# A change to a kernel

A Trainium2 kernel in Tile. Each change is traced through the code before it is run; then its result is given, and at the end why.

## The inputs

From the reference program:

~~~python
D_MODEL = 2048
BATCH = 1
SEQ = 256
DEPTH = 1
DEC_BATCH = 1
DEC_SEQ = 32
PAST_LEN = 128
CHUNK = 64
Q_BLOCK = 128
N_MEM = 256
EPS = 1e-6
NEG_INF = -1e30
GLA_HEADS = 4
GLA_DK = 128
GLA_DV = 256
GLA_GATE_RANK = 16
GLA_GATE_NORM = 16.0
DIFF_HEADS = 4
DIFF_DH = 64
DIFF_DV = 128
MEM_HEADS = 4
MEM_DH = 128
REL_BUCKETS = 32
REL_MAX_DIST = 128
D_FF = 5504
GLA_QK = GLA_HEADS * GLA_DK
GLA_V = GLA_HEADS * GLA_DV
DIFF_QK = DIFF_HEADS * 2 * DIFF_DH
DIFF_V = DIFF_HEADS * DIFF_DV
MEM_W = MEM_HEADS * MEM_DH
MIX_WIDTH = GLA_V + DIFF_V + MEM_W
SPLITS = (GLA_QK, GLA_QK, GLA_V, GLA_V, GLA_GATE_RANK, DIFF_QK, DIFF_QK, DIFF_V, MEM_W)
IN_WIDTH = GLA_QK * 2 + GLA_V * 2 + GLA_GATE_RANK + DIFF_QK * 2 + DIFF_V + MEM_W
kernel_name = 'hybrid_gla_diffattn_memory_macaron_step'
_first_inputs = setup_inputs
_narrow_inputs = setup_inputs
~~~

## The kernel

This version passes the check below. Parts that the changes do not touch are left out, as marked.

~~~python
import math
from collections import deque
from contextlib import ExitStack
import concourse.bass as bass
import concourse.tile as tile
from concourse import mybir
from concourse.masks import make_identity
from concourse._compat import with_exitstack
F32 = mybir.dt.float32
F32R = mybir.dt.float32r
I32 = mybir.dt.int32
AF = mybir.ActivationFunctionType
ALU = mybir.AluOpType
AX = mybir.AxisListType
PSUM = bass.MemoryType.PSUM
DRAM = bass.MemoryType.DRAM
P = 128
NT = 288
D = 2048
# ... lines 20 to 24 left out
TT = ((0, 128), (128, 128), (256, 32))
ACT_SET = "natural_log_exp_and_others"
C_GQ, C_GK, C_GV, C_GR, C_GLR, C_DQ, C_DK, C_DV, C_MQ = 0, 512, 1024, 2048, 3072, 3088, 3600, 4112, 4624
# ... lines 28 to 39 left out
):
    nc = tc.nc
    pe, dve, act, sp = nc.tensor, nc.vector, nc.scalar, nc.sync
    def pool(name, bufs=1, **kw):
        return ctx.enter_context(tc.tile_pool(name=name, bufs=bufs, **kw))
    const = pool("const")
    wsp = pool("wsp", 5)
    wrp = pool("wrp", 3)
    c4p = pool("c4p", 6)
    sqp = pool("sqp", 2)
    smp = pool("smp", 14)
    psm = pool("psm", 2, space=PSUM)
    ps1 = pool("ps1", 2, space=PSUM)
    ps2 = pool("ps2", 1, space=PSUM)
    dram = pool("dram", 1, space=DRAM)
    def c4(name):
        return c4p.tile([P, 1024], F32, tag="c4", name=name)
    def s1(name):
        return ps1.tile([P, 512], F32, tag="s1", name=name)
    def s2(name):
        return ps2.tile([P, 2, 512], F32, tag="s2", name=name)
    def sm(name):
        return smp.tile([P, 32], F32, tag="sm", name=name)
    def sq2(name):
        return sqp.tile([P, 2, NT], F32, tag="sq", name=name)
    def mm(out, lhsT, rhs, start=True, stop=True):
        pe.matmul(out, lhsT, rhs, start=start, stop=stop)
    def tr(out, in_):
        k = in_.shape[0]
        pe.transpose(out, in_, ident[:k, :k])
    def tt(out, a, b, op):
        dve.tensor_tensor(out, a, b, op=op)
    def mul(out, a, b):
        dve.tensor_tensor(out, a, b, op=ALU.mult)
    def ts(out, a, s):
        dve.tensor_scalar(out, a, s, None, op0=ALU.mult)
    def stt(out, a, s, b, op0, op1):
        dve.scalar_tensor_tensor(out, a, s, b, op0=op0, op1=op1)
    def split(hi, lo, src):
        act.copy(hi, src)
        tt(lo, src, hi.bitcast(F32), ALU.subtract)
    def gscale(out, src, g):
        act.activation(out, src, AF.Copy, scale=g)
    def gsplit(hi, lo, src, g):
        gscale(hi, src, g)
        stt(lo, src, g, hi.bitcast(F32), ALU.mult, ALU.subtract)
# ... lines 86 to 88 left out
    def add_group(w, r0, nks, cols, nc_):
        for nk in nks:
            chunks.append((w, r0, nk, cols, nc_))
# ... lines 92 to 95 left out
    def add_ffn(wi, wo):
        F = NF * P
        for a, b in HALVES:
            f = a
            while f < b:
                if f + 1 < b:
                    add_group(wi, 0, [4] * 4, [f * P], 256)
                    add_group(wi, 0, [4] * 4, [F + f * P], 256)
                    f += 2
                else:
                    add_group(wi, 0, [4] * 4, [f * P, F + f * P], 128)
# ... lines 107 to 114 stand in the diff
    add_ffn(w_ffn1_in[0], w_ffn1_out[0])
    for kind, c0, g in MIX:
        if kind == "glr":
            add_group(w_in[0], 0, [16], [c0], 16)
        else:
            add_group(w_in[0], 0, [4] * 4, [c0 + g * 256], 256)
# ... lines 121 to 125 left out
    nxt = [0, 0, 0]
    def load_chunk(i):
        w, r0, nk, cols, nc_ = chunks[i]
        t = wsp.tile([P, 1024], F32, tag="ws", name=f"ws{i}")
        n = nc_ * len(cols)
        v = t[:, :nk * n].rearrange("p (k c) -> p k c", c=n)
        for j, c0 in enumerate(cols):
            sp.dma_start(v[:, :, j * nc_:(j + 1) * nc_],
                         w[r0:r0 + nk * P, c0:c0 + nc_].rearrange("(k p) c -> p k c", p=P))
# ... lines 135 to 143 left out
    def loads_to(i):
        while nxt[0] <= min(i, len(chunks) - 1):
            load_chunk(nxt[0])
            nxt[0] += 1
    def splits_to(i):
        while nxt[1] <= min(i, len(chunks) - 1):
            split_chunk(nxt[1])
            nxt[1] += 1
    def consume():
        i = nxt[2]
        nxt[2] += 1
# ... lines 155 to 157 left out
    class Thread:
        def __init__(self, lag):
            self.q, self.lag, self.ready = deque(), lag, 0
        def add(self, fn, mark=None, lag=None, delay=1):
            if not self.q:
                self.ready = max(self.ready, nxt[2] + delay)
            self.q.append((fn, mark, self.lag if lag is None else lag))
        def step(self):
            fn, mark, lag = self.q.popleft()
            fn()
# ... lines 168 to 191 stand in the diff
            t.step()
    def gemm(nchunk, xs, nblk=2):
        ps = psm.tile([P, 2, 512], F32, tag="m", name=f"m{nxt[2]}")
        k = 0
        for ci in range(nchunk):
            nk, (wh, wl) = consume()
            for part in range(2):
                for b in range(nblk):
                    cs = slice(b * P, (b + 1) * P)
                    o = ps[:, b, :NT]
                    for j in range(nk):
                        xh, xl = xs(k + j)
                        if part == 0:
                            mm(o, wh[:, j, cs], xh, ci == 0 and j == 0, False)
                            mm(o, wh[:, j, cs], xl, False, False)
                        else:
                            mm(o, wl[:, j, cs], xh, False, ci == nchunk - 1 and j == nk - 1)
            k += nk
            if ci < nchunk - 1:
                side()
        return ps
    fstack = [None]
    def open_ffn():
        st = ExitStack()
        fstack[0] = (st, st.enter_context(tc.tile_pool(name=f"h{nxt[2]}", bufs=1)),
                     st.enter_context(tc.tile_pool(name=f"ft{nxt[2]}", bufs=1)))
# ... lines 218 to 222 left out
    sp.dma_start(gmem, mem_norm.rearrange("o (r c) -> (o r) c", c=P))
    mems = []
    for j, n in enumerate((1, 3, 4, 4)):
        t = c4(f"mem{j}").rearrange("p (m c) -> p m c", c=512)
        src = mem_prompt[0, :, j * 512:(j + 1) * 512].rearrange("(m p) c -> p m c", p=P)
        if j == 0:
            sp.dma_start(t[:, :, :256], src[:, :, :256])
            loads_to(0)
            sp.dma_start(t[:, :, 256:], src[:, :, 256:])
        else:
# ... lines 233 to 238 stand in the diff
    exp_tables()
    ident = const.tile([P, P], F32, name="ident")
    make_identity(nc, ident)
    ones = const.tile([P, P], F32, name="ones")
    dve.memset(ones, 1.0)
    x_res = const.tile([P, KB, NT], F32, name="x_res")
    uh = const.tile([P, KB, NT], F32R, name="uh")
    ul = const.tile([P, KB, NT], F32R, name="ul")
    acc = const.tile([P, 2, NT], F32, name="acc")
    G = const.tile([P, G_N], F32, name="G")
    dkc = const.tile([P, 4, P], F32, name="dkc")
    dvc = const.tile([P, 512], F32, name="dvc")
    Bx = const.tile([P, 4, 384], F32, name="Bx")
    Bs = const.tile([P, 160], F32, name="Bs")
    lam = const.tile([P, 1], F32, name="lam")
    mkn = ft.tile([P, P], F32, name="mkn")
# ... lines 255 to 260 left out
    def rsq(out, src, n, rows=P, scale=1.0):
        w = src.shape[1]
        v, r, t = (sm(f"rs{k}")[:rows, :w] for k in range(3))
        dve.tensor_scalar(v, src, 1.0 / n, EPS, op0=ALU.mult, op1=ALU.add)
        act.activation(r, v, AF.Ln)
        act.activation(r, r, AF.Exp, scale=-0.5)
        mul(t, v, r)
        stt(t, t, -0.5 * scale, r, ALU.mult, ALU.mult)
        stt(out, t, 1.5 * scale, r, ALU.add, ALU.mult)
    T3 = (0, 128, 160)
    def tok_sums(ps, blocks):
        for t, t0 in enumerate(T3):
            for j, b in enumerate(blocks):
                mm(ps[:, t:t + 1], b[:, t0:t0 + P], ones[:, 0:1], j == 0, j == len(blocks) - 1)
    def diags(r, d):
        d = d.rearrange("p (t c) -> p t c", c=P)
        for t in range(3):
            ts(d[:, t, :], ident, r[:, t:t + 1])
        return d
    def tok_spread(ps, diag):
        for t, t0 in enumerate(T3):
            mm(ps[:, t0:t0 + P], ones, diag[:, t, :])
    fresh = [True]
    def prep_sq(i):
        if fresh[0]:
            act.activation(acc, x_res[:, 2 * i:2 * i + 2, :], AF.Square)
            fresh[0] = False
        else:
            sq = sq2("sq")
            act.activation(sq, x_res[:, 2 * i:2 * i + 2, :], AF.Square)
            tt(acc, acc, sq, ALU.add)
# ... lines 292 to 295 left out
    def later_R(name, tables=True):
        st = {}
        def a():
            if tables:
                exp_tables()
            ps = s1(f"ss_{name}")
            tok_sums(ps, [acc[:, 0, :], acc[:, 1, :]])
            st["r"] = sm(f"r_{name}")
            rsq(st["r"][:, 0:3], ps[:, 0:3], float(D))
            fresh[0] = True
            st["dg"] = diags(st["r"], sq2("dg").rearrange("p a c -> p (a c)")[:, :384])
        def b():
            ps = s1(f"sp_{name}")
            tok_spread(ps, st["dg"])
            R = const.tile([P, NT], F32, tag="R", name=f"R_{name}")
            act.copy(R, ps[:, :NT])
            Rt[0] = R
        t_main.add(a, delay=2)
        t_main.add(b, f"R_{name}")
    def Rb(n):
        return Rt[0].unsqueeze(1).to_broadcast([P, n, NT])
    hp = fstack[0][1]
    mTh = hp.tile([P, 22, NT], F32R, tag="hh", name="mTh").rearrange("p a t -> p (a t)")[:, :4096]
    mTl = hp.tile([P, 22, NT], F32R, tag="hl", name="mTl").rearrange("p a t -> p (a t)")[:, :4096]
    mTh = mTh.rearrange("p (k m) -> p k m", m=256)
    mTl = mTl.rearrange("p (k m) -> p k m", m=256)
    mss = sm("mss")
    mrs = sm("mrs")
    pt = s1("gT")
    tr(pt[:, :16], gmem)
    act.copy(G[:, :16], pt[:, :16])
    def mem_piece(i):
        j, q = divmod(i, 2)
        pv = s1(f"mt{i}").rearrange("p (k m) -> p k m", m=256)
# ... lines 330 to 333 left out
            kb = 2 * i + k
            gsplit(mTh[:, kb, :], mTl[:, kb, :], pv[:, k, :], gcol(G_MEM + kb))
    def mem_squares(j):
        for m in range(2):
            act.activation(mems[j][:, m, :], mems[j][:, m, :], AF.Square, accum_out=mss[:, 4 * m + j:4 * m + j + 1])
    def gains_a():
# ... lines 340 to 352 stand in the diff
        for b in range(2):
            for t, (t0, n) in enumerate(TT):
                c = (2 * o + b) * P
                tr(ps[:, b, t0:t0 + n], xtiles[half, t][:n, c:c + P])
        act.copy(x_res[:, 2 * i:2 * i + 2, :], ps[:, :, :NT])
        prep_u(i, G_F1)
        prep_sq(i)
    mkT_p, mv_p = {}, {}
    def mem_group(g):
        ps = psm.tile([P, 2, 512], F32, tag="m", name=f"mm{g}")
        if g == 0:
            mem_piece(0)
            splits_to(0)
            mem_piece(1)
            splits_to(1)
        for ci in range(8):
            nk, (wh, wl) = consume()
            for part in range(2):
                for m in range(2):
                    ms = slice(m * P, (m + 1) * P)
                    for j in range(nk):
                        k = 2 * ci + j
                        if part == 0:
                            mm(ps[:, m, :], mTh[:, k, ms], wh[:, j, :], k == 0, False)
                            mm(ps[:, m, :], mTl[:, k, ms], wh[:, j, :], False, False)
                        else:
                            mm(ps[:, m, :], mTh[:, k, ms], wl[:, j, :], False, k == 15)
            if g == 0:
                if ci < 6:
# ... lines 382 to 391 stand in the diff
            if ci < 7:
                side()
# ... lines 394 to 407 stand in the diff
        dve.reduce_sum(ks[:, 0:8], s.rearrange("p m (h d) -> p (m h) d", d=P), axis=AX.X)
        rsq(ks[:, 8:16], ks[:, 0:8], 128.0)
    def km_b():
        for j in range(8):
            stt(km8[:, j, :], km8[:, j, :], ks[:, 8 + j:9 + j], mkn, ALU.mult, ALU.mult)
        sp.dma_start(mem_k_prompt[0, 0].rearrange("(m p) h d -> p m (h d)", p=P), km)
    def km_c():
        mkT_p[0] = c4("mkT_p").rearrange("p (h m) -> p h m", m=256)
        for g in range(2):
            pv = s1(f"mkt{g}").rearrange("p (h m) -> p h m", m=256)
            for h in range(2):
# ... lines 419 to 435 stand in the diff
    def lam_a():
        ld = S["ld"] = sq2("ld").rearrange("p a c -> p (a c)")[:, :256]
        sp.dma_start(ld, diff_lambda[0].rearrange("a d -> (a d)").unsqueeze(0).partition_broadcast(P))
        sp.dma_start(gdk, diff_k_norm.partition_broadcast(P))
        sp.dma_start(mats, c_mats[:, 128:672])
    def lam_b():
        l4 = S.pop("ld").rearrange("p (a b d) -> p a b d", a=2, b=2)
        pr = sq2("pr").rearrange("p a c -> p (a c)")[:, :128].rearrange("p (a d) -> p a d", d=64)
        mul(pr, l4[:, :, 0, :], l4[:, :, 1, :])
        lt = S["lt"] = sm("lt")
        dve.reduce_sum(lt[:, 0:2], pr, axis=AX.X)
        act.activation(lt[:, 2:4], lt[:, 0:2], AF.Exp)
        stt(lam, lt[:, 2:3], LAM0, lt[:, 3:4], ALU.add, ALU.subtract)
    def gains_b():
        a = S["grow"] = c4("grow")[:, :P]
        for r, n, src in ((G_MIX, 16, norm_mix), (G_F2, 16, norm_ffn2), (G_FIN, 16, norm_final), (G_BG, 4, b_gla_g),
                          (G_GO, 2, gla_out_norm), (G_DO, 1, diff_out_norm)):
            sp.dma_start(a[r - 33:r - 33 + n, :], src.rearrange("o (r c) -> (o r) c", c=P))
        for c in range(2):
            sp.dma_start(a[G_DQ - 33:G_DQ - 32, c * 64:(c + 1) * 64], diff_q_norm)
    def gains_c():
        pt = s1("gT")
# ... lines 458 to 460 left out
        ts(gcol(G_DO), gcol(G_DO), 1.0 - LAM0)
    def mks_a():
        S["mks"] = view("mks")
        sp.dma_start(S["mks"], cache_mem_k[0, 0].rearrange("(m p) h d -> p m (h d)", p=P))
        S["mv_s"] = view("mv_s")
        sp.dma_start(S["mv_s"], cache_mem_v[0, 0].rearrange("(m p) h d -> p m (h d)", p=P))
    def mks_b(g):
        if g == 0:
            S["mkT_s"] = c4("mkT_s").rearrange("p (h m) -> p h m", m=256)
        pv = s1(f"mks{g}").rearrange("p (h m) -> p h m", m=256)
# ... lines 471 to 474 left out
    def dks_a():
        S["dks"] = c4("dks")
        sp.dma_start(S["dks"][:, :512], cache_diff_k[0, 0].rearrange("p h d -> p (h d)"))
        sp.dma_start(dvc, cache_diff_v[0, 0].rearrange("p h d -> p (h d)"))
    def dks_b():
        pt_ = s1("dkst")
        for h in range(4):
            tr(pt_[:, h * P:(h + 1) * P], S["dks"][:, h * P:(h + 1) * P])
        gscale(dkc.rearrange("p h k -> p (h k)"), pt_, gcol(G_DQ))
    bias_d = dram.tile([4, 384], F32, name="bias_d")
    def bias_a():
        a = S["oh"] = c4("oh")
        sp.dma_start(a[:32, :384], c_onehot)
        sp.dma_start(a[:32, 384:388], rel_bias_table)
        sp.dma_start(a[:, 800:928], c_mats[:, 0:128])
    def bias_b():
        a = S["oh"]
        ps = s1("brow")
# ... lines 493 to 496 left out
    def bias_d_():
        a = S["hank"] = c4("hank").rearrange("p (h c) -> p h c", c=256)
        sp.dma_start(a, bass.AP(bias_d.tensor, bias_d.offset, [[1, P], [384, 4], [1, 256]]))
    def bias_e(g):
        pv = s1(f"bt{g}").rearrange("p (h c) -> p h c", c=256)
        for h in range(2):
            mm(pv[:, h, :], S["oh"][:, 800:928], S["hank"][:, 2 * g + h, :])
        act.copy(Bx[:, 2 * g:2 * g + 2, 128:384], pv)
    def bias_f():
        for h in range(4):
            sp.dma_start(Bs[32 * h:32 * h + 32, :], Bx[0:32, h, 128:288])
    def bias_g():
        dve.memset(Bx[0:64, :, 320:384], NEG)
        dve.tensor_copy(Bx[:, :, 0:128], Bx[:, :, 256:384])
    def wg2_a():
        S["wg2"] = c4("wg2")[:16, :512]
        sp.dma_start(S["wg2"], w_gla_g2[0])
    def s0_a():
        a = S["s0"] = c4("s0_s").rearrange("p (h e) -> p h e", e=256)
        sp.dma_start(a, state_gla[0, 0].rearrange("h d e -> d h e"))
    for f in (lam_a, lam_b, gains_b, gains_c, mks_a, lambda: mks_b(0), lambda: mks_b(1), dks_a, dks_b, bias_a, bias_b, bias_c, bias_d_,
              lambda: bias_e(0), lambda: bias_e(1), bias_f, bias_g):
        t_mem.add(f, lag=4)
    t_mem.add(wg2_a)
    t_mem.add(s0_a, "prep")
    def ffn(tag, mark, g_next, final=False):
        hp, fp = fstack[0][1], fstack[0][2]
        def ft(nm, bufs):
            return fp.tile([P, 2, NT], F32, tag=nm, bufs=bufs, name=f"{nm}_{tag}")
        def u(k):
            return uh[:, k, :], ul[:, k, :]
        for half, (a, b) in enumerate(HALVES):
            hh = hp.tile([P, 22, NT], F32R, tag="hh", name=f"hh{tag}{half}")
            hl = hp.tile([P, 22, NT], F32R, tag="hl", name=f"hl{tag}{half}")
            f = a
            while f < b:
# ... lines 533 to 535 left out
                need(mark)
                gs = ft("gs", 1)[:, :n]
                sg = ft("sg", 2)[:, :n]
                mul(gs, ps[:, :n, :NT], Rb(n))
                act.activation(gs, gs, AF.Silu)
                mul(sg, gs, Rb(n))
                if pair:
                    side()
                    ps = gemm(4, u)
                    up = ps[:, :2, :NT]
                else:
                    up = ps[:, 1:2, :NT]
                hm = ft("hm", 1)[:, :n]
                mul(hm, up, sg)
                split(hh[:, f - a:f - a + n, :], hl[:, f - a:f - a + n, :], hm)
                f += n
                if f == NF:
                    exp_tables()
                side()
# ... lines 555 to 561 stand in the diff
                    else:
                        prep_u(g, g_next)
                        prep_sq(g)
                side()
    ffn("a", "R_ffn1", G_MIX)
    need("prep")
# ... lines 568 to 570 left out
    mxp = mstack.enter_context(tc.tile_pool(name="mxp", bufs=1))
    tlp = mstack.enter_context(tc.tile_pool(name="tlp", bufs=2))
    ttp = mstack.enter_context(tc.tile_pool(name="ttp", bufs=3))
    def t4(name, dt=F32):
        return t4p.tile([P, 4, NT], dt, tag="t4", name=name)
    def tL(name):
        return tlp.tile([P, 768], F32, tag="tL", name=name)
    def tT(name):
        return ttp.tile([P, 512], F32, tag="tT", name=name)
    cdh = mxp.tile([P, 8, NT], F32R, name="cdh")
    cdl = mxp.tile([P, 8, NT], F32R, name="cdl")
    aTs = [mxp.tile([P, NT], F32, name=f"aT{i}") for i in range(2)]
# ... lines 583 to 586 left out
    glr = mxp.tile([16, NT], F32, name="glr")
    rsm = mxp.tile([P, 9], F32, name="rsm")
    rsd = mxp.tile([P, 18], F32, name="rsd")
    osum = mxp.tile([P, 18], F32, name="osum")
    M = {}
    MS = 128 ** -0.5
    def head_sums(thread, key, rhs, n, w, out, scale):
        st = {}
        def a(g):
            if g == 0:
                st["sq"] = {}
            sq = st["sq"][g] = sq2("hsq")
            act.activation(sq, M[key][:, 2 * g:2 * g + 2, :], AF.Square)
        def b():
            ps = s1(f"hs_{key}")
            for g in range(2):
                for j in range(2):
                    h = 2 * g + j
                    for t in range(2):
                        c = (t * 4 + h) * w
                        mm(ps[:, c:c + w], st["sq"][g][:, j, t * P:(t + 1) * P], rhs)
                    mm(ps[32 * h:32 * h + 32, 8 * w:9 * w], st["sq"][g][:, j, 256:288], rhs)
# ... lines 609 to 625 stand in the diff
        ps = s2("msc")
# ... lines 627 to 639 stand in the diff
        pt_ = s1("mpT")[:, :256 * n]
        pv = pt_.rearrange("p (b q) -> p b q", b=2)
        for mb in range(2):
            for b in range(n):
                tr(pv[:, mb, b * P:(b + 1) * P], st["p"][:, b, mb * P:(mb + 1) * P])
        pT = tT("mpTs")[:, :256 * n]
        act.copy(pT, pt_)
        st["pT"] = pT.rearrange("p (b q) -> p b q", b=2)
    def mem_c(i):
        pT = M.pop(("mem", i))["pT"]
        ps = s1("mo")
        if i < 4:
            for mb in range(2):
                mm(ps[:, :256], mv_p[:, mb, i * P:(i + 1) * P], pT[:, mb, :], mb == 0, mb == 1)
# ... lines 654 to 661 left out
    def dk_a(t):
        t0, n = TT[t]
        st = M["dkt", t] = {}
        ps = st["ps"] = s1("dkt")
        for h in range(4):
            tr(ps[:n, h * P:(h + 1) * P], M["dk"][:, h, t0:t0 + n])
        sq = tT("dkq")
        act.activation(sq[:n, :], ps[:n, :], AF.Square)
        s = sm("dks")
        dve.reduce_sum(s[:n, 0:8], sq[:n, :].rearrange("p (g d) -> p g d", d=64), axis=AX.X)
        rsq(s[:n, 8:16], s[:n, 0:8], 64.0, rows=n)
        o = st["o"] = tT("dko")
# ... lines 674 to 676 left out
    def dk_b(t):
        t0, n = TT[t]
        o = M.pop(("dkt", t))["o"]
        dst = diff_k_prompt[0, 0, t0:t0 + n] if t < 2 else diff_k_sample[0, 0]
        sp.dma_start(dst.rearrange("p h d -> p (h d)"), o[:n, :])
        pv = s1("dkb").rearrange("p (h k) -> p h k", k=P)
        for h in range(4):
            tr(pv[:, h, :n], o[:n, h * P:(h + 1) * P])
        gscale(M["dk"][:, :, t0:t0 + n], pv[:, :, :n], gcol(G_DQ))
    def dv_a(t):
        t0, n = TT[t]
        if t == 0:
            M["dvt"] = mxp.tile([P, 3, 512], F32, tag="tk", name="dvt")
        ps = s1("dvt")
        for h in range(4):
            tr(ps[:n, h * P:(h + 1) * P], M["dv"][:, h, t0:t0 + n])
        act.copy(M["dvt"][:n, t, :], ps[:n, :])
# ... lines 694 to 745 stand in the diff
        pt_ = s1("daT")
        aT = tT("daTs")
        if i < 4:
            for j in range(3):
                tr(pt_[:, j * P:(j + 1) * P], a[:, j * P:(j + 1) * P])
            act.copy(aT[:, :384], pt_[:, :384])
# ... lines 752 to 757 left out
    def diff_c(i):
        aT = M.pop(("diff", i))["aT"]
        dvt = M["dvt"]
        ps = s1("do").rearrange("p (t d) -> p t d", d=P)
# ... lines 762 to 764 left out
        if i < 4:
            cs = slice(i * P, (i + 1) * P)
# ... lines 767 to 770 left out
        else:
            for h in range(4):
                cs = slice(h * P, (h + 1) * P)
                o = slice(32 * h, 32 * h + 32)
# ... lines 775 to 777 left out
        for t, j in enumerate(js):
            dve.tensor_copy(od[:, j, :], ps[:, t, :])
            act.activation(junk, od[:, j, :], AF.Square, accum_out=osum[:, j:j + 1])
    def od_a():
        od = M["od"]
        rsq(osum[:, 9:18], osum[:, 0:9], 128.0)
        mul(od, od, osum[:, 9:18].unsqueeze(2).to_broadcast([P, 9, P]))
    def od_b(g):
        od = M["od"]
        ps = s1("odt")
        if g < 2:
# ... lines 789 to 791 left out
            hs = slice(2 * g, 2 * g + 2)
# ... lines 793 to 797 left out
    def gla_z(hp_):
        if hp_ == 0:
            M["GB"] = t4("GB")
        ps = s2("gz")
# ... lines 802 to 811 left out
        act.activation(s, s, AF.Exp, scale=-1.0)
    def gla_g2():
        s, gb = M["S"], M["GB"]
        act.activation(s, s, AF.Ln, bias=1.0)
# ... lines 816 to 820 left out
        act.activation(gb, s, AF.Exp, scale=1.0 / 16.0)
# ... lines 822 to 825 left out
    def gla_k1(g):
        s = M["S"][:, 2 * g:2 * g + 2, :]
        e = M["E3", g] = sq2("E3")
        for h in range(2):
            b = s[:, h, 0:256].rearrange("p (c t) -> p c t", t=64)
            tt(e[:, h, 0:256].rearrange("p (c t) -> p c t", t=64),
               b[:, :, 63:64].to_broadcast([P, 4, 64]), b, ALU.subtract)
        tt(e[:, :, 256:288], s[:, :, 287:288].to_broadcast([P, 2, 32]), s[:, :, 256:288], ALU.subtract)
        act.activation(e, e, AF.Exp, scale=1.0 / 16.0)
        act.activation(s, s, AF.Exp, scale=-1.0 / 16.0)
    def gla_k2(g):
        s, k = M["S"][:, 2 * g:2 * g + 2, :], M["gk"][:, 2 * g:2 * g + 2, :]
        mul(s, s, k)
        mul(k, k, M.pop(("E3", g)))
    def gla_kdt(t):
        t0, n = TT[t]
        if t == 0:
            M["kdt"] = mxp.tile([P, 3, 512], F32, tag="tk", name="kdt")
        ps = s1("kdt")
        for h in range(4):
            tr(ps[:n, h * P:(h + 1) * P], M["gk"][:, h, t0:t0 + n])
        act.copy(M["kdt"][:n, t, :], ps[:n, :])
    def gla_v(h):
        raw = M.pop(("gv", h))
        hs = slice(h * 256, (h + 1) * 256)
        ps = s1("gvt")
# ... lines 852 to 856 left out
        ps = s1("gvts")
# ... lines 858 to 860 left out
    def gla_A(h):
        ke, qe = M["S"], M["GB"]
        ps = s1("gA")
        for t, (t0, n) in enumerate(TT):
            mm(ps[:n, t0:t0 + n], ke[:, h, t0:t0 + n], qe[:, h, t0:t0 + n])
        aT = aTs[h % 2]
        for t in range(2):
            ts_ = slice(t * P, (t + 1) * P)
# ... lines 869 to 871 left out
        pe_ = s1("gKe")
        for c in (0, 2):
            mm(pe_[:, 128 * c:128 * c + 256], kdt[0:64, c // 2, h * P:(h + 1) * P],
               gvt[c // 2][0:64, h * 256:(h + 1) * 256])
        st = M["st", h] = c4("st").rearrange("p (c e) -> p c e", e=256)
        act.copy(st[:, 0, :], pe_[:, 0:256])
        act.copy(st[:, 2, :], pe_[:, 256:512])
# ... lines 879 to 889 stand in the diff
        stt(st[:, 3, :], st[:, 2, :], dec[:, h, 3:4], po[:, 256:512], ALU.mult, ALU.add)
        ss = M["ss", h] = tT("gss")
        stt(ss[:, :256], S["s0"][:, h, :], dec[:, h, 4:5], pS[:, :256], ALU.mult, ALU.add)
    def gla_C(h):
        st = M.pop(("st", h))
        aT, qe, gvt, s0 = aTs[h % 2], M["GB"], M["gvt"], S["s0"]
        sp.dma_start(gla_state_prompt[0, 0, h], st[:, 3, :])
        sp.dma_start(gla_state_sample[0, 0, h], M.pop(("ss", h))[:, :256])
        ps = s2("go")
        for b in range(2):
            vs = slice(h * 256 + b * P, h * 256 + (b + 1) * P)
            es = slice(b * P, (b + 1) * P)
# ... lines 902 to 911 left out
        dve.tensor_copy(O, ps[:, :, :NT])
        sq = M["gsq", h] = sq2("gsq")
        act.activation(sq, O, AF.Square)
    def gla_D(h):
        sq = M.pop(("gsq", h))
        ps = s1("gn")
        tok_sums(ps, [sq[:, 0, :], sq[:, 1, :]])
        O = M["O", h // 2][:, 2 * (h % 2):2 * (h % 2) + 2, :]
        mul(O, O, M["sgr"][h // 2][:, 2 * (h % 2):2 * (h % 2) + 2, :])
        r = sm("gr")
        rsq(r[:, 0:3], ps[:, 0:3], 256.0)
        M["gdg", h] = diags(r, tT("gdg")[:, :384])
    def gla_E(h):
        ps = s1("gsp")
# ... lines 926 to 928 left out
        for b in range(2):
            j = 2 * (h % 2) + b
            o = M["O", h // 2][:, j, :]
            stt(o, o, gcol(G_GO + b), ps[:, :NT], ALU.mult, ALU.mult)
        js = slice(2 * (h % 2), 2 * (h % 2) + 2)
# ... lines 934 to 938 left out
    for kind, c0, g in MIX:
        if kind == "glr":
            ps = psm.tile([P, 2, 512], F32, tag="m", name="mglr")
            nk, (wh, wl) = consume()
            for j in range(nk):
                o = ps[:16, 0, :NT]
                mm(o, wh[:, j, :], uh[:, j, :], j == 0, False)
                mm(o, wh[:, j, :], ul[:, j, :], False, False)
                mm(o, wl[:, j, :], uh[:, j, :], False, j == nk - 1)
            mul(glr, ps[:16, 0, :NT], Rt[0][:16, :])
            for f in (lambda: gla_z(0), lambda: gla_z(1), gla_g1, gla_g2):
# ... lines 950 to 958 stand in the diff
        need("R_mix")
        pv = ps[:, :, :NT]
        if kind in ("mq", "dq", "dk", "dv", "gk"):
            if g == 0:
                M[kind] = t4(kind)
# ... lines 964 to 988 stand in the diff
                t_diff.add(lambda k=k: od_b(k), "diff" if k == 2 else None, lag=1)
        elif kind == "gq":
            need("E1")
            raw = sq2("gqraw")
            mul(raw, pv, Rb(2))
            qe = M["GB"][:, 2 * g:2 * g + 2, :]
            stt(qe, raw, 128 ** -0.5, qe, ALU.mult, ALU.mult)
        elif kind == "gv":
            if g == 0:
                need("mem")
                need("diff")
                M["gvt"] = [c4(f"gvt{t}") for t in range(3)]
                for t in range(3):
                    t_gla.add(lambda t=t: gla_kdt(t), lag=1)
            raw = M["gv", g] = sq2("gvraw")
            mul(raw, pv, Rb(2))
            t_gla.add(lambda g=g: gla_v(g), lag=1)
            def f1(g=g):
                gla_A(g)
# ... lines 1008 to 1016 stand in the diff
            if g == 3:
                t_gla.add(lambda: gla_D(3), delay=2)
                t_gla.add(lambda: gla_E(3), "gla")
        side()
    for half in range(2):
        if half == 1:
            need("gla")
        for g in range(8):
            if half == 0:
# ... lines 1026 to 1028 left out
            xs = x_res[:, 2 * g:2 * g + 2, :]
            tt(xs, xs, ps[:, :, :NT], ALU.add)
            if half == 1:
                prep_u(g, G_F2)
                prep_sq(g)
            side()
# ... lines 1035 to 1037 left out
    Y = {}
    last_sq = []
    def final_pair(g):
        if not Y:
            for t in range(3):
                for hf in range(2):
# ... lines 1044 to 1053 stand in the diff
            prep_sq(g)
        hf, c0 = divmod(g * 256, 1024)
        def f():
            ps = s1("yt")
            for t in range(2):
                for b in range(2):
                    tr(ps[:, t * 256 + b * P:t * 256 + (b + 1) * P], xg[:, b, t * P:(t + 1) * P])
            for t in range(2):
                act.copy(Y[t, hf][:, c0:c0 + 256], ps[:, t * 256:(t + 1) * 256])
            ps = s1("yts")
            for b in range(2):
                tr(ps[:, b * P:(b + 1) * P], xg[:, b, 160:288])
            act.copy(Y[2, hf][96:128, c0:c0 + 256], ps[96:128, :256])
        t_main.add(f, f"y{g}", delay=2)
        if g == 6:
            def f7():
                ps = s1("yss0")
                tok_sums(ps, [acc[:, 0, :], acc[:, 1, :]])
                act.copy(yr[:, 4:7], ps[:, 0:3])
            t_main.add(f7)
# ... lines 1074 to 1081 stand in the diff
        rows = slice(0, P) if t < 2 else slice(96, P)
        y = Y[t, hf][rows, :]
        if k % 2 == 0:
            ts(y, y, yr[rows, t:t + 1])
        else:
            gscale(y, y, yr[rows, t:t + 1])
        dst = y_prompt[0, t * P:(t + 1) * P] if t < 2 else y_sample[0]
        sp.dma_start(dst[:, hf * 1024:(hf + 1) * 1024], y)
    close_ffn()
_INS = ['x_prompt', 'x_sample', 'mem_prompt', 'cache_diff_k', 'cache_diff_v', 'state_gla', 'cache_mem_k',
        'cache_mem_v', 'rel_bias_table', 'norm_ffn1', 'w_ffn1_in', 'w_ffn1_out', 'norm_mix', 'w_in', 'w_gla_g2',
        'b_gla_g', 'gla_out_norm', 'diff_q_norm', 'diff_k_norm', 'diff_lambda', 'diff_out_norm', 'mem_norm',
        'w_mem_kv', 'mem_q_norm', 'mem_k_norm', 'w_o', 'norm_ffn2', 'w_ffn2_in', 'w_ffn2_out', 'norm_final']
# ... lines 1095 to 1117 left out
def kernel(**inputs):
# ... lines 1119 to 1126 left out
    for name, a in given + list(zip(("c_mats", "c_onehot"), _consts())):
        arrays[f"in_{name}_dram"] = a
        args.append(nc.dram_tensor(f"in_{name}_dram", a.shape, _mybir.dt.from_np(a.dtype), kind="ExternalInput").ap())
    for i, shape in enumerate(_OUTS):
        args.append(nc.dram_tensor(f"out_{i}_dram", shape, _mybir.dt.float32, kind="ExternalOutput").ap())
# ... lines 1132 to 1136 left out
~~~

## The check

Each version is built for the chip and then run in the instruction-level simulator with its race detector on. The run must end, and the outputs must be finite and agree with the reference within bounds. A version can fail by a data race, a semaphore race, a deadlock, NaN or inf, wrong values, a read of memory that it has not written, or a refusal by the build. The simulator fills memory that was never written with NaN and refuses most reads of bytes that still belong to an earlier tile. Tile gives a tile its slot at its first write; tiles of one tag take their slots in the order in which the code first writes them, while other ready work may be reordered; a deadlock over slots is found when the kernel is built. The race detector takes semaphore waits and drains, with what follows from them, as order. Queue order serves between TensorE's matmuls and transposes, except in the row-tile case below; on another engine it does not order a compute instruction's write after an earlier compute instruction's read, whatever the distance. It also counts as data races, when nothing orders them, two engines on one PSUM bank and 32-partition quadrant, reads included; two matmuls from different row tiles of one tiling mode into one bank and quadrant; and two Pool instructions in which different Q7 cores both read or both write the same 16 partitions, the cores being counted from each operand's start partition. A wait on an engine's compute instruction covers its earlier compute instructions. Most reads of SBUF or PSUM bytes last written under another tensor's name are refused, padding included.

## Change 1, to the kernel above

~~~diff
--- before.py
+++ after.py
@@ -107,8 +107,8 @@
                     f += 1
             for g in range(8):
                 add_group(wo, a * P, kparts(b - a), [g * 256], 256)
-    MIX = [(k, c, g) for k, c, n in (("dq", C_DQ, 2), ("dk", C_DK, 2), ("dv", C_DV, 2), ("mq", C_MQ, 2),
-                                     ("gk", C_GK, 2), ("glr", C_GLR, 1), ("gr", C_GR, 4), ("gq", C_GQ, 2),
+    MIX = [(k, c, g) for k, c, n in (("gr", C_GR, 4), ("glr", C_GLR, 1), ("dq", C_DQ, 2), ("dk", C_DK, 2),
+                                     ("dv", C_DV, 2), ("mq", C_MQ, 2), ("gk", C_GK, 2), ("gq", C_GQ, 2),
                                      ("gv", C_GV, 4)) for g in range(n)]
     for g in range(2):
         add_group(w_mem_kv[0], 0, [2] * 8, [g * 512], 512)
@@ -168,24 +168,22 @@
             self.ready = nxt[2] + lag
             if mark:
                 done.add(mark)
-        def pipe(self, stages, n, mark=None, order=None, lag=None):
-            last = n + len(stages) - 2
-            for s in range(last + 1):
-                def f(s=s):
-                    for k in order or reversed(range(len(stages))):
-                        if 0 <= s - k < n:
-                            stages[k](s - k)
-                self.add(f, mark if s == last else None, lag=lag)
+        def pipe(self, steps, n, mark=None, lags=None):
+            rounds = n + max(age for st in steps for _, age in st)
+            for r in range(rounds):
+                for k, st in enumerate(steps):
+                    todo = [(fn, r - age) for fn, age in st if 0 <= r - age < n]
+                    if todo:
+                        self.add(lambda todo=todo: [fn(i) for fn, i in todo], lag=lags[k] if lags else None)
+            if mark:
+                self.add(lambda: None, mark)
     done = set()
     t_main, t_mem, t_diff, t_gla = threads = [Thread(1), Thread(2), Thread(2), Thread(2)]
-    turn = [0]
-    def side():
-        for k in range(len(threads)):
-            t = threads[(turn[0] + k) % len(threads)]
-            if t.q and t.ready <= nxt[2]:
-                turn[0] = (turn[0] + k + 1) % len(threads)
+    def side(most=2):
+        for t in threads:
+            if most and t.q and t.ready <= nxt[2]:
                 t.step()
-                return
+                most -= 1
     def need(mark):
         while mark not in done:
             t = next(t for t in threads if any(x[1] == mark for x in t.q))
@@ -233,6 +231,15 @@
             sp.dma_start(t, src)
         mems.append(t)
         loads_to(n)
+    xtiles = {}
+    def load_x(half, t):
+        t0, n = TT[t]
+        a = c4(f"x{half}{t}")
+        src = x_prompt[0, t0:t0 + n] if t < 2 else x_sample[0]
+        sp.dma_start(a[:n, :], src[:, half * 1024:(half + 1) * 1024])
+        xtiles[half, t] = a
+    load_x(0, 0)
+    load_x(0, 1)
     garow = ft.tile([17, P], F32, name="garow")
     sp.dma_start(garow[0:16, :], norm_ffn1.rearrange("o (r c) -> (o r) c", c=P))
     sp.dma_start(garow[16:17, :], mem_q_norm)
@@ -340,13 +347,6 @@
         pt = s1("gT")
         tr(pt[:, :17], garow)
         act.copy(G[:, 16:33], pt[:, :17])
-    xtiles = {}
-    def load_x(half, t):
-        t0, n = TT[t]
-        a = c4(f"x{half}{t}")
-        src = x_prompt[0, t0:t0 + n] if t < 2 else x_sample[0]
-        sp.dma_start(a[:n, :], src[:, half * 1024:(half + 1) * 1024])
-        xtiles[half, t] = a
     def x_step(i):
         half, o = divmod(i, 4)
         ps = s2(f"xt{i}")
@@ -382,10 +382,10 @@
                     mem_piece(ci + 2)
                 if ci % 2 == 0:
                     mem_squares(ci // 2)
-                for c, h, t in ((0, 0, 0), (0, 0, 1), (0, 0, 2), (2, 1, 0), (4, 1, 1), (6, 1, 2)):
+                for c, h, t in ((0, 0, 2), (2, 1, 0), (4, 1, 1), (6, 1, 2)):
                     if c == ci:
                         load_x(h, t)
-                if ci == 2:
+                if ci == 5:
                     t_main.add(gains_a)
                     for i in range(8):
                         t_main.add(lambda i=i: x_step(i), f"x{i}")
@@ -394,14 +394,16 @@
         return ps
     def view(name):
         return c4(name).rearrange("p (m c) -> p m c", c=512)
-    ps = mem_group(0)
-    dve.reduce_sum(mrs[:, 0:2], mss[:, 0:8].rearrange("p (m j) -> p m j", j=4), axis=AX.X)
-    rsq(mrs[:, 2:4], mrs[:, 0:2], float(D))
+    psk = mem_group(0)
     km = ft.tile([P, 2, 512], F32, tag="km", name="km")
     ks = sm("ks")
-    for m in range(2):
-        ts(km[:, m, :], ps[:, m, :], mrs[:, 2 + m:3 + m])
     km8 = km.rearrange("p m (h d) -> p (m h) d", d=P)
+    def km_0():
+        sp.dma_start(mkn, mem_k_norm.partition_broadcast(P))
+        dve.reduce_sum(mrs[:, 0:2], mss[:, 0:8].rearrange("p (m j) -> p m j", j=4), axis=AX.X)
+        rsq(mrs[:, 2:4], mrs[:, 0:2], float(D))
+        for m in range(2):
+            ts(km[:, m, :], psk[:, m, :], mrs[:, 2 + m:3 + m])
     def km_a():
         s = ft.tile([P, 2, 512], F32, tag="kq", name="kq")
         act.activation(s, km, AF.Square)
@@ -419,17 +421,19 @@
                 for m in range(2):
                     tr(pv[:, h, m * P:(m + 1) * P], km8[:, 4 * m + 2 * g + h, :])
             gscale(mkT_p[0][:, 2 * g:2 * g + 2, :], pv, gcol(G_MQ))
-    t_mem.add(km_a)
-    t_mem.add(km_b)
-    t_mem.add(km_c)
     side()
-    sp.dma_start(mkn, mem_k_norm.partition_broadcast(P))
-    ps = mem_group(1)
+    psv = mem_group(1)
     mv_p = view("mv_p")
-    for m in range(2):
-        ts(mv_p[:, m, :], ps[:, m, :], mrs[:, 2 + m:3 + m])
-    t_mem.add(lambda: sp.dma_start(mem_v_prompt[0, 0].rearrange("(m p) h d -> p m (h d)", p=P), mv_p))
+    def mv_0():
+        for m in range(2):
+            ts(mv_p[:, m, :], psv[:, m, :], mrs[:, 2 + m:3 + m])
+    def mv_1():
+        sp.dma_start(mem_v_prompt[0, 0].rearrange("(m p) h d -> p m (h d)", p=P), mv_p)
     need("x7")
+    km_0()
+    mv_0()
+    for f in (km_a, km_b, km_c, mv_1):
+        t_mem.add(f)
     later_R("ffn1", tables=False)
     side()
     S = {}
@@ -555,7 +559,14 @@
             for g in range(8):
                 ps = gemm(len(kparts(b - a)), lambda k: (hh[:, k, :], hl[:, k, :]))
                 xs = x_res[:, 2 * g:2 * g + 2, :]
-                stt(xs, ps[:, :, :NT], 0.5, xs, ALU.mult, ALU.add)
+                if final and half == 1 and g == 7:
+                    sq = sq2("sql")
+                    last_sq.append(sq)
+                    for j in range(2):
+                        stt(xs[:, j, :], ps[:, j, :NT], 0.5, xs[:, j, :], ALU.mult, ALU.add)
+                        act.activation(sq[:, j, :], xs[:, j, :], AF.Square)
+                else:
+                    stt(xs, ps[:, :, :NT], 0.5, xs, ALU.mult, ALU.add)
                 if half == 1:
                     if final:
                         final_pair(g)
@@ -609,17 +620,6 @@
             rsq(out, ps[:, 0:9 * w], n, scale=scale)
         thread.add(lambda: (a(0), a(1)))
         thread.add(b)
-    def mem_softmax(sv, p, rs):
-        n = sv.shape[1]
-        m = sm("mx")
-        dve.reduce_max(m[:, 0:n], sv, axis=AX.X)
-        stt(m[:, 2:2 + n], m[:, 0:n], -1.0, rs, ALU.mult, ALU.mult)
-        for q in range(n):
-            act.activation(p[:, q, :], sv[:, q, :], AF.Exp, bias=m[:, 2 + q:3 + q], scale=rs[:, q:q + 1],
-                           accum_out=m[:, 4 + q:5 + q])
-        dve.reciprocal(m[:, 6:6 + n], m[:, 4:4 + n])
-        for q in range(n):
-            ts(p[:, q, :], p[:, q, :], m[:, 6 + q:7 + q])
     def mem_a(i):
         st = M["mem", i] = {}
         q = M["mq"]
@@ -627,13 +627,29 @@
         if i < 4:
             for b in range(2):
                 mm(ps[:, b, :256], q[:, i, b * P:(b + 1) * P], mkT_p[0][:, i, :])
-            p = st["p"] = tT("mp")[:, :512].rearrange("p (a m) -> p a m", m=256)
-            mem_softmax(ps[:, :, :256], p, rsm[:, 0:8].rearrange("p (t h) -> p t h", h=4)[:, :, i])
+            st["s"], st["rs"] = ps[:, :, :256], rsm[:, 0:8].rearrange("p (t h) -> p t h", h=4)[:, :, i]
         else:
             for h in range(4):
                 mm(ps[32 * h:32 * h + 32, 0, :256], q[:, h, 256:288], S["mkT_s"][:, h, :])
-            p = st["p"] = tT("mps")[:, :256].rearrange("p (a m) -> p a m", m=256)
-            mem_softmax(ps[:, 0:1, :256], p, rsm[:, 8:9])
+            st["s"], st["rs"] = ps[:, 0:1, :256], rsm[:, 8:9]
+    def mem_e(i):
+        st = M["mem", i]
+        sv, rs = st["s"], st["rs"]
+        n = sv.shape[1]
+        p = st["p"] = tT("mp")[:, :256 * n].rearrange("p (a m) -> p a m", m=256)
+        m = st["m"] = sm("mx")
+        dve.reduce_max(m[:, 0:n], sv, axis=AX.X)
+        stt(m[:, 2:2 + n], m[:, 0:n], -1.0, rs, ALU.mult, ALU.mult)
+        for q in range(n):
+            act.activation(p[:, q, :], sv[:, q, :], AF.Exp, bias=m[:, 2 + q:3 + q], scale=rs[:, q:q + 1],
+                           accum_out=m[:, 4 + q:5 + q])
+    def mem_n(i):
+        st = M["mem", i]
+        m, p = st["m"], st["p"]
+        n = p.shape[1]
+        dve.reciprocal(m[:, 6:6 + n], m[:, 4:4 + n])
+        for q in range(n):
+            ts(p[:, q, :], p[:, q, :], m[:, 6 + q:7 + q])
     def mem_b(i):
         st = M["mem", i]
         n = 2 if i < 4 else 1
@@ -694,52 +710,54 @@
     def dv_out():
         sp.dma_start(diff_v_prompt[0, 0].rearrange("(t p) h d -> p t (h d)", p=P), M["dvt"][:, 0:2, :])
         sp.dma_start(diff_v_sample[0, 0].rearrange("p h d -> p (h d)"), M["dvt"][:32, 2, :])
-    def diff_softmax(L, ps, bias, rs, segs):
-        m = sm("dm")
+    SEG_P, SEG_S = ((0, 128), (128, 384)), ((0, 160),)
+    def diff_a(i):
+        st = M["diff", i] = {}
+        q, k = M["dq"], M["dk"]
+        ps = st["s"] = s2("dsc")
+        for c in range(2):
+            r = slice(64 * c, 64 * c + 64)
+            if i < 4:
+                mm(ps[:, c, 0:128], q[r, i, 0:128], k[r, i, 0:128])
+                mm(ps[:, c, 128:384], q[r, i, 128:256], k[r, i, 0:256])
+                continue
+            for h in range(4):
+                o = slice(32 * h, 32 * h + 32)
+                mm(ps[o, c, 0:128], q[r, h, 256:288], dkc[r, h, :])
+                mm(ps[o, c, 128:160], q[r, h, 256:288], k[r, h, 256:288])
+    def diff_s(i):
+        st = M["diff", i]
+        ps = st["s"]
+        L = st["L"] = tL("dL")[:, :768 if i < 4 else 320].rearrange("p (c k) -> p c k", c=2)
+        m = st["m"] = sm("dm")
+        segs = SEG_P if i < 4 else SEG_S
+        bias = Bx[:, i, :] if i < 4 else Bs
         ns = len(segs)
         mv = m[:, 0:2 * ns].rearrange("p (c s) -> p c s", s=ns)
         for j, (c0, c1) in enumerate(segs):
             for c in range(2):
-                stt(L[:, c, c0:c1], ps[:, c, c0:c1], rs[c][j], bias[:, c0:c1], ALU.mult, ALU.add)
+                k = j * 8 + i * 2 + c if i < 4 else 16 + c
+                stt(L[:, c, c0:c1], ps[:, c, c0:c1], rsd[:, k:k + 1], bias[:, c0:c1], ALU.mult, ALU.add)
             dve.reduce_max(mv[:, :, j:j + 1], L[:, :, c0:c1], axis=AX.X)
         ts(m[:, 4:4 + 2 * ns], m[:, 0:2 * ns], -1.0)
+    def diff_e(i):
+        st = M["diff", i]
+        L, m, segs = st["L"], st["m"], SEG_P if i < 4 else SEG_S
+        ns = len(segs)
         for j, (c0, c1) in enumerate(segs):
             for c in range(2):
                 k = c * ns + j
                 act.activation(L[:, c, c0:c1], L[:, c, c0:c1], AF.Exp, bias=m[:, 4 + k:5 + k],
                                accum_out=m[:, 8 + k:9 + k])
-        return m
-    def diff_mix(L, m, segs):
+    def diff_n(i):
+        st = M["diff", i]
+        L, m, segs = st["L"], st["m"], SEG_P if i < 4 else SEG_S
         ns = len(segs)
         dve.reciprocal(m[:, 12:12 + 2 * ns], m[:, 8:8 + 2 * ns])
         ts(m[:, 12 + ns:12 + 2 * ns], m[:, 12 + ns:12 + 2 * ns], lam[:, 0:1])
         for j, (c0, c1) in enumerate(segs):
             ts(L[:, 1, c0:c1], L[:, 1, c0:c1], m[:, 12 + ns + j:13 + ns + j])
             stt(L[:, 0, c0:c1], L[:, 0, c0:c1], m[:, 12 + j:13 + j], L[:, 1, c0:c1], ALU.mult, ALU.subtract)
-    SEG_P, SEG_S = ((0, 128), (128, 384)), ((0, 160),)
-    def diff_a(i):
-        st = M["diff", i] = {}
-        q, k = M["dq"], M["dk"]
-        ps = s2("dsc")
-        if i < 4:
-            for c in range(2):
-                r = slice(64 * c, 64 * c + 64)
-                mm(ps[:, c, 0:128], q[r, i, 0:128], k[r, i, 0:128])
-                mm(ps[:, c, 128:384], q[r, i, 128:256], k[r, i, 0:256])
-            L = st["L"] = tL("dL").rearrange("p (c k) -> p c k", c=2)
-            rs = [[rsd[:, t * 8 + i * 2 + c:t * 8 + i * 2 + c + 1] for t in range(2)] for c in range(2)]
-            st["m"] = diff_softmax(L, ps, Bx[:, i, :], rs, SEG_P)
-        else:
-            for c in range(2):
-                r = slice(64 * c, 64 * c + 64)
-                for h in range(4):
-                    o = slice(32 * h, 32 * h + 32)
-                    mm(ps[o, c, 0:128], q[r, h, 256:288], dkc[r, h, :])
-                    mm(ps[o, c, 128:160], q[r, h, 256:288], k[r, h, 256:288])
-            L = st["L"] = tL("dLs")[:, :320].rearrange("p (c k) -> p c k", c=2)
-            rs = [[rsd[:, 16 + c:17 + c]] for c in range(2)]
-            st["m"] = diff_softmax(L, ps, Bs, rs, SEG_S)
-        diff_mix(L, st["m"], SEG_P if i < 4 else SEG_S)
     def diff_b(i):
         st = M["diff", i]
         a = st["L"][:, 0, :]
@@ -879,11 +897,11 @@
     def gla_B(h):
         st = M["st", h]
         kdt, gvt = M["kdt"], M["gvt"]
-        po = s1("gKo")
+        pb = s2("gKo")
+        po, pS = pb[:, 0, :], pb[:, 1, :]
         for c in (1, 3):
             mm(po[:, 128 * (c - 1):128 * (c - 1) + 256], kdt[64:128, c // 2, h * P:(h + 1) * P],
                gvt[c // 2][64:128, h * 256:(h + 1) * 256])
-        pS = s1("gKs")
         mm(pS[:, :256], kdt[0:32, 2, h * P:(h + 1) * P], gvt[2][0:32, h * 256:(h + 1) * 256])
         stt(st[:, 1, :], st[:, 0, :], dec[:, h, 1:2], po[:, 0:256], ALU.mult, ALU.add)
         stt(st[:, 2, :], st[:, 1, :], dec[:, h, 2:3], st[:, 2, :], ALU.mult, ALU.add)
@@ -950,9 +968,7 @@
                 t_gla.add(f)
             t_gla.add(gla_g3, "E1")
             t_gla.add(gla_g4)
-            for g in range(2):
-                t_gla.add(lambda g=g: gla_k1(g))
-                t_gla.add(lambda g=g: gla_k2(g))
+            t_gla.add(lambda: gla_k1(0))
             side()
             continue
         ps = gemm(4, u)
@@ -964,25 +980,28 @@
             mul(M[kind][:, 2 * g:2 * g + 2, :], pv, Rb(2))
         if kind == "gr":
             if g % 2 == 0:
-                if g == 2:
-                    need("mem")
                 M.setdefault("sgr", []).append(t4("sgr"))
             raw = M["sgr"][g // 2][:, 2 * (g % 2):2 * (g % 2) + 2, :]
             mul(raw, pv, Rb(2))
             act.activation(raw, raw, AF.Silu)
             if g == 3:
                 exp_tables()
+        elif kind == "gk" and g == 1:
+            t_gla.add(lambda: gla_k2(0), lag=1)
+            t_gla.add(lambda: gla_k1(1))
+            t_gla.add(lambda: gla_k2(1))
         elif kind == "mq" and g == 1:
             head_sums(t_mem, "mq", ones[:, 0:1], 128.0, 1, rsm, MS)
-            t_mem.pipe((mem_a, mem_b, mem_c), 5, "mem")
+            t_mem.pipe([[(mem_a, 0), (mem_c, 2), (mem_b, 1), (mem_e, 0)], [(mem_n, 0)]], 5, "mem", lags=(1, 2))
         elif kind == "dq" and g == 1:
             head_sums(t_diff, "dq", bcols, 64.0, 2, rsd, DS)
         elif kind == "dk" and g == 1:
-            t_diff.pipe((dk_a, dk_b), 3)
+            t_diff.pipe([[(dk_b, 1), (dk_a, 0)]], 3)
         elif kind == "dv" and g == 1:
             for t in range(3):
                 t_diff.add(lambda t=t: dv_a(t), lag=1)
-            t_diff.pipe((diff_a, diff_b, diff_c), 5, order=(0, 2, 1), lag=3)
+            t_diff.pipe([[(diff_a, 0), (diff_c, 2), (diff_b, 1), (diff_s, 0)], [(diff_e, 0)], [(diff_n, 0)]], 5,
+                        lags=(1, 1, 1))
             t_diff.add(dv_out, lag=1)
             t_diff.add(od_a)
             for k in range(3):
@@ -1008,9 +1027,9 @@
                 if g:
                     gla_D(g - 1)
             def f2(g=g):
-                gla_B(g)
                 if g:
                     gla_E(g - 1)
+                gla_B(g)
             t_gla.add(f1, lag=1)
             t_gla.add(f2, lag=1)
             t_gla.add(lambda g=g: gla_C(g), lag=1)
@@ -1044,10 +1063,6 @@
                     Y[t, hf] = c4(f"y{t}{hf}")
         xp = x_res[:, 2 * g:2 * g + 2, :]
         xg = fstack[0][2].tile([P, 2, NT], F32, tag="sg", bufs=2, name="xg")
-        if g == 7:
-            sq = sq2("sql")
-            act.activation(sq, xp, AF.Square)
-            last_sq.append(sq)
         for b in range(2):
             ts(xg[:, b, :], xp[:, b, :], gcol(G_FIN + 2 * g + b))
         if g < 7:
@@ -1074,8 +1089,11 @@
     yr = sm("yr")
     ffn("b", "R_ffn2", None, final=True)
     ps = s1("yss")
-    tok_sums(ps, [last_sq[0][:, 0, :], last_sq[0][:, 1, :]])
+    for j in range(2):
+        for t, t0 in enumerate(T3):
+            mm(ps[:, 4 * j + t:4 * j + t + 1], last_sq[0][:, j, t0:t0 + P], ones[:, 0:1])
     tt(yr[:, 8:11], ps[:, 0:3], yr[:, 4:7], ALU.add)
+    tt(yr[:, 8:11], ps[:, 4:7], yr[:, 8:11], ALU.add)
     rsq(yr[:, 0:3], yr[:, 8:11], float(D))
     need("y7")
     for k, (hf, t) in enumerate(((0, 0), (0, 1), (0, 2), (1, 2), (1, 0), (1, 1))):
~~~

### Trace

1. The hunks, in order.
- MIX reordered: gr, glr, dq, dk, dv, mq, gk, gq, gv; touches t4 tag and thread timing.
- `pipe` takes steps with ages; `side` runs up to two threads in fixed priority.
- `load_x` moved up; x00 and x01 loaded after the four mem tiles (tag c4, 6 bufs).
- mem_group: remaining loads; `gains_a` and `x_step` queued at ci 5 instead of ci 2.
- `km_0`, `mv_0`, `mv_1`: PSUM tiles psk and psv (tag m, 2 bufs) are read after `need("x7")`.
- ffn: last group squares into `sq2("sql")` per j.
- Memory softmax split into mem_a, mem_e, mem_n (s2, tT, sm).
- Diff softmax split into diff_a, diff_s, diff_e, diff_n (s2, tL, sm).
- gla_B: po and pS become the two banks of one s2 tile.
- gla_k1(0) stays after glr; k2(0), k1(1), k2(1) go after gk; `need("mem")` at gr removed.
- f2 order swapped; final sums into columns 0:3 and 4:7.

2. Tag c4 at the start: does it run out? mem0..3, x00, x01 take 6 slots. x02 (ci 0) needs mem0 released by mem_piece(0), (1) and mem_squares(0); x10 at ci 2 takes mem1, x11 at ci 4 mem2, x12 at ci 6 mem3. All these readers are written before the load. `mv_p = view("mv_p")` is first written in `mv_0`, after x7, when x tiles are free. Live then: mv_p, with mkT_p to follow in `km_c`. Enough slots.

3. `gains_a` at ci 5 writes G[:, 16:33]; x_step's `prep_u(i, G_F1)` follows it in t_main. `gcol(G_MQ)` is read in km_c, later still. mss is complete at ci 6 and km_0 reads it after. `mkn` is loaded in km_0 before km_b. Each has its writer first.

4. Tag m: psk and psv fill both slots; x_step uses s2, mem_piece s1. km_0 and mv_0 are written before the first ffn gemm, so the slots come free. mv_0 reads mrs[:, 2:4], written by km_0 one call earlier.

5. Tag sq (2 bufs): `gla_k1(0)` allocates `e = M["E3", g] = sq2("E3")`, and its last reader is `mul(k, k, M.pop(("E3", g)))` in gla_k2(0), now queued only at gk g==1. Which sq tiles are first written between the two? Count chunks from c, the value of nxt[2] after the glr consume. Each gemm(4) calls side after chunks 1, 2, 3, and the loop calls it after chunk 4. t_gla holds z0, z1, g1, g2, g3, g4, k1(0), ready c+1, lag 2: c+1, c+3, c+5, c+7, c+9, c+11, and k1(0) at c+13 at the earliest. dq g0 and g1 cover c+1..c+8. At c+8 `head_sums(t_diff, "dq", ...)` is queued, ready c+9: `a(0), a(1)` take two hsq tiles at c+9, and b at c+11 reads both. With `most=2` both threads step. These two are released by b before E3 is written at c+13. No conflict here.

6. Further on: dk is c+9..c+16, dv c+17..c+24, mq c+25..c+32, gk c+33..c+40. At c+32 `head_sums(t_mem, "mq", ...)` is queued. At c+33 `thread.add(lambda: (a(0), a(1)))` runs: `st["sq"][g] = sq2("hsq")` for g = 0 and 1. E3(0) has held one slot since c+13. hsq0 takes the other. hsq1 needs a slot: either E3(0) or hsq0 must be released.

7. Can hsq0 be released before hsq1 is written? Its readers are in b: `mm(ps[:, c:c + w], st["sq"][g][:, j, ...], rhs)`, with g = 0 first. These matmuls need hsq0 and the s1 tile `hs_mq` only. If ready work may be reordered here, the g = 0 matmuls can finish, hsq0 is released and hsq1 takes its slot. The condition is that `s1("hs_mq")` gets its slot. s1 tiles written before it in code: diff_b and diff_c tiles, which do not depend on hsq1. This path opens, so the count of three live sq tiles is not by itself a deadlock. A second exit exists: gla_k2(0) needs gk g1, whose gemm needs only tag m and a t4 slot.

8. Tag t4: its pool line lies in lines 568 to 570, left out. New order of allocation: sgr0, sgr1, then GB, dq, M["S"] (S allocation left out), dk, dv, mq, gk, besides O and od (left out). Live at gk g0: sgr0, sgr1, GB, S, dq, dk, mq, gk, with dv freed by dv_a at c+25..c+27: up to 8. The diff pipe starts about c+28, 5 rounds of three steps plus two tails at lag 1, so dq and dk are last read by diff_a(4) near c+40 in code, after gk's write at c+36. diff_a(4) depends on s2, tL, tT and s1 order. The slot count is not printed; the printed lines neither show nor exclude a cycle.

9. Tag s2 (1 buf): diff_a and diff_s sit in one step; mem_a and mem_e sit in one step. Each s2 tile's readers are written before the next allocation. If gk waited for dq's slot: diff_a(4) follows mem_a(0..) in s2 order; mem_e needs rsm, which needs hsq1, which step 7 frees without gk. The chain stays open.

10. Tag tL (2): round r step 0 runs diff_b(r-1), then diff_s(r) allocates L(r); live L(r-1), L(r). Tag tT (3) with both pipes interleaved: diff holds aT(r-1) from diff_b in round r to diff_c in round r+1; mem holds p(r) and pT(r-1). In a mem step: mem_c frees pT(r-2), mem_b allocates pT(r-1) beside p(r-1) and aT: 3, then mem_e takes p(r-1)'s slot. In a diff step diff_c frees aT before diff_b allocates: with p and pT, 3. `junk` and lines 762 to 764 are left out. The printed count just fits.

11. Index check: `k = j * 8 + i * 2 + c` equals the old `t * 8 + i * 2 + c` with t = j; sample 16 + c. The diff_a row tiles c = 0, 1 write banks 0 and 1, as before. mem_n(r) precedes mem_b(r) one round later; diff_n likewise.

12. gla_B: po (row tile 64:128) is bank 0 and pS (rows 0:32) bank 1 of the s2 tile; different banks close the row-tile rule. Each matmul has start and stop; readers are all on DVE. gla_C's `s2("go")` follows those reads.

13. gla_k1(0) overwrites `s` heads 0, 1 after g3, g4, as before; k2(0) finds M["gk"] set. Silu at gr ends with `exp_tables()` before glr's Exp steps. `need("R_mix")` precedes gr's `Rb`, and so glr's `Rt[0]`.

14. Final: sql is written at g = 7; prep_sq runs for g < 7 only. Columns 0:3 and 4:7 are written and read; column 3 is untouched. `yr[:, 4:7]` comes from f7, queued at g 6 behind y6 (ready +2, then lag 1), so both step inside g 7's gemm if it has at least four chunks; 21 k-blocks at 256 columns give six.

15. Weighing. No fault is certain from the printed lines. The riskiest places are the sq tag with E3 held across the mq squares, closed by b's loop reading g = 0 first, and the t4 peak of about 8, whose slot count is not printed. A slot deadlock at build is the main alternative, but a pass is somewhat more likely.

Verdict before the run: it passes the check (chance of passing: 58 in 100).

### Result

The version deadlocked.

~~~text
DeadlockException: Deadlock detected!
Tile hsq_10774 (needed by I-10775, InstActivation from kernel.py::610) is waiting for a slot of tag 'sq' of pool 'sqp' (bufs=2); all of that tag's slots are held by E3_10003, hsq_10772.
Tile ws341_10841 (needed by I-10842, InstDMACopy from kernel.py::133) is waiting for a slot of tag 'ws' of pool 'wsp' (bufs=5); all of that tag's slots are held by ws336_10620, ws337_10656, ws338_10706, ws339_10742, ws340_10782.
Tile hs_mq_10871 (needed by I-10872, InstMatmult from kernel.py::66) is waiting for a slot of tag 's1' of pool 'ps1' (bufs=2); all of that tag's slots are held by daT_10826, do_10817.
If the tiles on a line above must be live at the same time, raise bufs= for their tag or give some of them another tag.
  line 1150, in kernel: with _tile.TileContext(nc) as tc:
~~~

## Trying a fix

The first line says that hsq_10774, the second square tile of the mq `head_sums`, waits for `sq` while E3_10003 and hsq_10772 hold both slots. Step 6 counts these three; step 7's two exits are shut. `hs_mq` needs an `s1` slot, held by `do` and `daT` of the diff round queued between mq's `a` and `b`. Their readers include `act.activation(junk, ...)` and `act.copy(aT...)`, behind the stalled activation on its engine. E3's last reader, `gla_k2(0)`, needs gk's second group, which is later still. The `ws` line is likely a consequence. Queuing `gla_k1(0)` after glr without `gla_k2(0)` set it off. With two `sq` slots and both mq squares held at once, E3 must not be live across them. Pairing k1 with k2 after gk supplies that without another buffer, and keeps E3(1) from spanning `side` calls too.

~~~diff
--- before.py
+++ after.py
@@ -969,5 +969,4 @@
             t_gla.add(gla_g3, "E1")
             t_gla.add(gla_g4)
-            t_gla.add(lambda: gla_k1(0))
             side()
             continue
@@ -988,7 +987,6 @@
                 exp_tables()
         elif kind == "gk" and g == 1:
-            t_gla.add(lambda: gla_k2(0), lag=1)
-            t_gla.add(lambda: gla_k1(1))
-            t_gla.add(lambda: gla_k2(1))
+            t_gla.add(lambda: (gla_k1(0), gla_k2(0)), lag=1)
+            t_gla.add(lambda: (gla_k1(1), gla_k2(1)))
         elif kind == "mq" and g == 1:
             head_sums(t_mem, "mq", ones[:, 0:1], 128.0, 1, rsm, MS)
~~~

At c+33 the mq squares find both `sq` slots free of E3, and `b` at c+35 releases them before the first k1 and k2 pair, after c+40. Each E3 is then written and consumed within one step, and the order on `M["S"]` stays. The main risk is a second fault that this one hid: gk's first group makes about eight live `t4` tiles while dq and dk are still read, and that pool's slot count is not printed. Chance of passing: 55 in 100.

The patched version deadlocked.

~~~text
DeadlockException: Deadlock detected!
Tile gk_10921 (needed by I-10922, InstTensorTensor from kernel.py::73) is waiting for a slot of tag 't4' of pool 't4p' (bufs=8); all of that tag's slots are held by GB_9586, S_9720, dk_9970, dq_9687, mq_10563, od_10812, sgr_9125, sgr_9372.
Tile ws344_10997 (needed by I-10998, InstDMACopy from kernel.py::133) is waiting for a slot of tag 'ws' of pool 'wsp' (bufs=5); all of that tag's slots are held by ws339_10736, ws340_10776, ws341_10835, ws342_10891, ws343_10930.
Tile dsc_10969 (needed by I-10970, InstMatmult from kernel.py::66) is waiting for a slot of tag 's2' of pool 'ps2' (bufs=1); all of that tag's slots are held by msc_10960.
If the tiles on a line above must be live at the same time, raise bufs= for their tag or give some of them another tag.
  line 1148, in kernel: with _tile.TileContext(nc) as tc:
~~~

### A second try, on top of the first

The `sq` line is gone: the first cause was right, and it hid a second fault that step 8 left open. Now gk_10921 waits for tag `t4`, whose 8 slots hold sgr twice, GB, S, dq, dk, mq and od. `M[kind] = t4(kind)` for gk is written at c+36. The diff rounds begin at c+28 and take three chunks each, so `diff_a(4)`, last reader of dq and dk, comes at c+40, behind that write. Step 8 counted up to 8; od makes nine. The `dsc` and `ws` waits are likely consequences. MIX's new order set it off. A repair must write gk after `diff_a(4)`: gq, which takes no `t4` tile and only needs E1, can go first, moving gk to c+44. Each k pair is queued with its own gk group, so both finish before gv.

~~~diff
--- before.py
+++ after.py
@@ -109,5 +109,5 @@
                 add_group(wo, a * P, kparts(b - a), [g * 256], 256)
     MIX = [(k, c, g) for k, c, n in (("gr", C_GR, 4), ("glr", C_GLR, 1), ("dq", C_DQ, 2), ("dk", C_DK, 2),
-                                     ("dv", C_DV, 2), ("mq", C_MQ, 2), ("gk", C_GK, 2), ("gq", C_GQ, 2),
+                                     ("dv", C_DV, 2), ("mq", C_MQ, 2), ("gq", C_GQ, 2), ("gk", C_GK, 2),
                                      ("gv", C_GV, 4)) for g in range(n)]
     for g in range(2):
@@ -986,7 +986,6 @@
             if g == 3:
                 exp_tables()
-        elif kind == "gk" and g == 1:
-            t_gla.add(lambda: (gla_k1(0), gla_k2(0)), lag=1)
-            t_gla.add(lambda: (gla_k1(1), gla_k2(1)))
+        elif kind == "gk":
+            t_gla.add(lambda g=g: (gla_k1(g), gla_k2(g)), lag=1)
         elif kind == "mq" and g == 1:
             head_sums(t_mem, "mq", ones[:, 0:1], 128.0, 1, rsm, MS)
~~~

At c+44 dq and dk are past their last reader, so gk joins GB, S, two sgr, mq and od: seven of eight slots. The gq products at c+36 and c+40 follow mq's `b` at c+35, so `sq` holds; g3 and g4 ran near c+11, before gq overwrites GB. The k pairs fall about c+45 and c+51. Left-out lines and the still unrun interleaving of the memory and diff pipes in `tT` and `s1` are the remaining risk. Chance of passing: 66 in 100.

The patched version passed the check.

The runs bear out both causes; the patched version was not run on a chip. The two patches together cure both faults, giving up the early `gla_k1(0)` and gk before gq. No run tested the last patch's two hunks apart.

Four corrections: "needs gk's second group" is false, since of gk `gla_k2(0)` reads only `M["gk"][:, 0:2, :]` and was merely queued at `g == 1`; "must write gk after `diff_a(4)`" is too strong, as a ninth slot would also serve if SBUF has room for it. "Their readers include `act.activation(junk, ...)`" is false: that activation reads `od`, and the printed reader of `do` is `dve.tensor_copy(od[:, j, :], ps[:, t, :])`. The message shows both `s1` slots held; that the copy out of `daT` stands behind the stalled activation is inferred, and the printed lines do not settle what holds `do`. "Both finish before gv" is false too: by the try's own count the second pair runs at about c+51, inside the gemm of gv's first group, though still ahead of `gla_kdt` on the same thread.

## Why change 1 failed

Tiles of one tag that are live together cannot outnumber its bufs, unless one can be released without waiting for the tile that is short of a slot. Before the change dq, mq and gk came ahead of glr, so both `head_sums` pairs had run before the first E3 was written, and none fell between `gla_k1(g)` and `gla_k2(g)`, which were adjacent steps.

The second fault follows the same rule in `t4`. GB, S and the two sgr tiles used to be written after gk; the new MIX put them ahead of it, and they stay live beside the attention tiles.

On a chip. The build stops while the instructions are being ordered, so no program exists and nothing reaches a chip.

The trace in hindsight. Step 6 found the three tiles; step 7 dismissed them. It said of the s1 tiles "diff_b and diff_c tiles, which do not depend on hsq1" and concluded "This path opens", without listing those tiles' readers or asking where they stand on their engine.

The second exit, "whose gemm needs only tag m and a t4 slot", is false: `gemm` also calls `consume()`, which needs weight chunks. The `t4` slot that it took for granted was missing too, as the second run showed. Step 9 leaned on step 7 with "hsq1, which step 7 frees without gk. The chain stays open", and step 15 repeated the closure and ranked a pass first. The second run shows step 9's chain shut even with the `sq` wait gone: gk waits for a `t4` slot while `dsc`, which must come before dq and dk are released, waits for the `s2` slot that `msc` holds.

Step 8 suspected the right tag and had dq and dk live past gk's write. It named od but left it out of the count at gk, so its peak came out one short of the nine that the second message shows.

To carry over. When a change moves a tile's first write away from its last reader, or reorders the writers of a tag, list every allocation of that tag in between, and treat a count above bufs as a likely build deadlock. Accept an early release as an exit only after following the slots it needs in other tags and, where each engine issues in the order written, as under `tc.manual_schedule()` in this kernel, checking whether their readers come after the waiting instruction on its engine, or wait for work that does.
